# Slot scheduling of the attention prologue: the first norm statistics, the Q/K transposes, and the load of the replicated small weights

A Trainium2 kernel in Tile, reviewed for correctness before it was run.

## The reference

~~~python
import jax
import jax.numpy as jnp
from jax import lax
import numpy as np
D_MODEL = 1024
BATCH = 1
SEQ = 256
DEPTH = 2
N_MIXERS = 2
N_LAYERS_A = (DEPTH + 1) // 2
N_LAYERS_B = DEPTH // 2
A_HEADS = 16
A_HEAD_DIM = D_MODEL // A_HEADS
A_GROUPS = ((128, 1), (512, 4), (2048, 16))
A_N_GROUPS = len(A_GROUPS)
A_PAD = A_GROUPS[-1][0]
Q_BLOCK = 128
B_INNER = 2 * D_MODEL
B_HEADS = 4
B_HEAD_DIM = B_INNER // B_HEADS
B_CONV = 4
B_QKV_BLOCK = 4
B_CHUNK = 128
D_FF = 4 * D_MODEL
PLE_DIM = 256
EPS = 1e-6
NEG_INF = -1e30
kernel_name = 'hybrid_dilated_attn_mlstm_trunk'
def rms_norm(x, g):
    xf = x.astype(jnp.float32)
    y = xf * lax.rsqrt(jnp.mean(xf * xf, axis=-1, keepdims=True) + EPS)
    return (y * g.astype(jnp.float32)).astype(x.dtype)
def alibi_slopes(n):
    return jnp.asarray([2.0 ** (-8.0 * (h + 1) / n) for h in range(n)], jnp.float32)
def dilated_attention(h, w_qkv, q_gain, k_gain, w_o):
    B, S, _ = h.shape
    qkv = (h @ w_qkv).reshape(B, S, A_N_GROUPS, 3, A_HEADS, A_HEAD_DIM)
    q = rms_norm(qkv[:, :, :, 0], q_gain[:, None, :])
    k = rms_norm(qkv[:, :, :, 1], k_gain[:, None, :])
    v = qkv[:, :, :, 2]
    pad = ((0, 0), (A_PAD, 0), (0, 0), (0, 0))
    k_pads = [jnp.pad(k[:, :, g], pad) for g in range(A_N_GROUPS)]
    v_pads = [jnp.pad(v[:, :, g], pad) for g in range(A_N_GROUPS)]
    slopes = alibi_slopes(A_HEADS)
    scale = A_HEAD_DIM ** -0.5
    n_blocks = S // Q_BLOCK
    q_blocks = jnp.moveaxis(q.reshape(B, n_blocks, Q_BLOCK, A_N_GROUPS, A_HEADS, A_HEAD_DIM), 1, 0)
    def block(args):
        blk, qb = args
        t = blk * Q_BLOCK + jnp.arange(Q_BLOCK)
        lses, outs = [], []
        for g, (window, dil) in enumerate(A_GROUPS):
            n_keys = window // dil + 1
            dist = jnp.arange(n_keys) * dil
            pos = t[:, None] - dist[None, :]
            kg = jnp.take(k_pads[g], pos + A_PAD, axis=1)
            vg = jnp.take(v_pads[g], pos + A_PAD, axis=1)
            s = jnp.einsum('bqhd,bqjhd->bhqj', qb[:, :, g], kg).astype(jnp.float32) * scale
            s = s - slopes[:, None, None] * dist.astype(jnp.float32)
            s = jnp.where((pos >= 0)[None, None], s, NEG_INF)
            lse = jax.nn.logsumexp(s, axis=-1)
            pr = jnp.exp(s - lse[..., None]).astype(vg.dtype)
            outs.append(jnp.einsum('bhqj,bqjhd->bqhd', pr, vg))
            lses.append(lse)
        wgt = jax.nn.softmax(jnp.stack(lses, axis=0), axis=0)
        return jnp.einsum('gbhq,gbqhd->bqhd', wgt.astype(outs[0].dtype), jnp.stack(outs, axis=0))
    o = lax.map(block, (jnp.arange(n_blocks), q_blocks))
    o = jnp.moveaxis(o, 0, 1).reshape(B, S, D_MODEL)
    return o @ w_o
def causal_depthwise_conv(x, w, b):
    y = lax.conv_general_dilated(
        x, w[:, None, :].astype(x.dtype), window_strides=(1,),
        padding=((B_CONV - 1, 0),), dimension_numbers=('NWC', 'WIO', 'NWC'),
        feature_group_count=x.shape[-1])
    return y + b
def block_diag_proj(x, w):
    B, S, C = x.shape
    nb, blk, _ = w.shape
    return jnp.einsum('bsnj,njk->bsnk', x.reshape(B, S, nb, blk), w).reshape(B, S, C)
def mlstm_chunkwise(q, k, v, i_pre, f_pre):
    B, NH, S, DH = q.shape
    L = B_CHUNK
    NC = S // L
    k = k * DH ** -0.5
    logf = jax.nn.log_sigmoid(f_pre)
    def to_chunks(a):
        return jnp.moveaxis(a.reshape(B, NH, NC, L, *a.shape[3:]), 2, 0)
    causal = jnp.tril(jnp.ones((L, L), dtype=bool))
    def step(carry, inp):
        C, n, m = carry
        qt, kt, vt, it, lf = inp
        b = jnp.cumsum(lf, axis=-1)
        d_mat = jnp.where(causal, b[..., :, None] - b[..., None, :] + it[..., None, :], NEG_INF)
        inter = b + m[..., None]
        m_t = jnp.maximum(inter, jnp.max(d_mat, axis=-1))
        s = jnp.einsum('bhtd,bhsd->bhts', qt, kt) * jnp.exp(d_mat - m_t[..., None])
        sc = jnp.exp(inter - m_t)
        num = sc[..., None] * jnp.einsum('bhtd,bhde->bhte', qt, C) + jnp.einsum('bhts,bhse->bhte', s, vt)
        den = sc * jnp.einsum('bhtd,bhd->bht', qt, n) + jnp.sum(s, axis=-1)
        h = num / jnp.maximum(jnp.abs(den), jnp.exp(-m_t))[..., None]
        b_last = b[..., -1]
        g = b_last[..., None] - b + it
        m_new = jnp.maximum(b_last + m, jnp.max(g, axis=-1))
        decay = jnp.exp(b_last + m - m_new)
        wk = kt * jnp.exp(g - m_new[..., None])[..., None]
        C_new = decay[..., None, None] * C + jnp.einsum('bhsd,bhse->bhde', wk, vt)
        n_new = decay[..., None] * n + jnp.sum(wk, axis=2)
        return (C_new, n_new, m_new), h
    init = (jnp.zeros((B, NH, DH, DH), jnp.float32),
            jnp.zeros((B, NH, DH), jnp.float32),
            jnp.full((B, NH), NEG_INF, jnp.float32))
    _, hs = lax.scan(step, init, (to_chunks(q), to_chunks(k), to_chunks(v), to_chunks(i_pre), to_chunks(logf)))
    return jnp.moveaxis(hs, 0, 2).reshape(B, NH, S, DH)
def mlstm_mixer(h, w_up, conv_w, conv_b, w_q, w_k, w_v, w_gate, b_gate, h_gain, skip, w_down):
    B, S, _ = h.shape
    xz = h @ w_up
    xm, z = xz[..., :B_INNER], xz[..., B_INNER:]
    xc = jax.nn.silu(causal_depthwise_conv(xm, conv_w, conv_b))
    q = block_diag_proj(xc, w_q)
    k = block_diag_proj(xc, w_k)
    v = block_diag_proj(xm, w_v)
    gates = (jnp.concatenate([q, k, v], axis=-1) @ w_gate).astype(jnp.float32) + b_gate.astype(jnp.float32)
    i_pre = jnp.transpose(gates[..., :B_HEADS], (0, 2, 1))
    f_pre = jnp.transpose(gates[..., B_HEADS:], (0, 2, 1))
    def heads(a):
        return jnp.transpose(a.reshape(B, S, B_HEADS, B_HEAD_DIM), (0, 2, 1, 3)).astype(jnp.float32)
    hc = mlstm_chunkwise(heads(q), heads(k), heads(v), i_pre, f_pre)
    hc = rms_norm(jnp.transpose(hc, (0, 2, 1, 3)), h_gain.reshape(B_HEADS, B_HEAD_DIM))
    hc = hc.reshape(B, S, B_INNER).astype(h.dtype)
    out = (hc + skip * xc) * jax.nn.silu(z)
    return out @ w_down
def squared_relu_mlp(h, w1, w2):
    return jnp.square(jax.nn.relu(h @ w1)) @ w2
def setup_inputs(seed: int = 0) -> dict:
    key = jax.random.key(seed)
    keys = jax.random.split(key, 32)
    counter = [0]
    def nrm(shape, scale):
        kk = keys[counter[0]]
        counter[0] += 1
        return scale * jax.random.normal(kk, shape, jnp.float32)
    def gain(shape):
        return 1.0 + nrm(shape, 0.01)
    NA, NB = N_LAYERS_A, N_LAYERS_B
    n_blk = B_INNER // B_QKV_BLOCK
    f_bias = jnp.linspace(3.0, 6.0, B_HEADS, dtype=jnp.float32)
    return {
        'x': nrm((BATCH, SEQ, D_MODEL), 1.0),
        'p': nrm((DEPTH, BATCH, SEQ, PLE_DIM), 1.0),
        'a_norm': gain((NA, D_MODEL)),
        'a_w_qkv': nrm((NA, D_MODEL, A_N_GROUPS * 3 * D_MODEL), D_MODEL ** -0.5),
        'a_q_gain': gain((NA, A_N_GROUPS, A_HEAD_DIM)),
        'a_k_gain': gain((NA, A_N_GROUPS, A_HEAD_DIM)),
        'a_w_o': nrm((NA, D_MODEL, D_MODEL), D_MODEL ** -0.5),
        'b_norm': gain((NB, D_MODEL)),
        'b_w_up': nrm((NB, D_MODEL, 2 * B_INNER), D_MODEL ** -0.5),
        'b_conv_w': nrm((NB, B_CONV, B_INNER), B_CONV ** -0.5),
        'b_conv_b': nrm((NB, B_INNER), 0.01),
        'b_w_q': nrm((NB, n_blk, B_QKV_BLOCK, B_QKV_BLOCK), B_QKV_BLOCK ** -0.5),
        'b_w_k': nrm((NB, n_blk, B_QKV_BLOCK, B_QKV_BLOCK), B_QKV_BLOCK ** -0.5),
        'b_w_v': nrm((NB, n_blk, B_QKV_BLOCK, B_QKV_BLOCK), B_QKV_BLOCK ** -0.5),
        'b_w_gate': nrm((NB, 3 * B_INNER, 2 * B_HEADS), (3 * B_INNER) ** -0.5),
        'b_b_gate': jnp.concatenate([nrm((NB, B_HEADS), 0.1), f_bias[None, :] + nrm((NB, B_HEADS), 0.01)], axis=-1),
        'b_h_gain': gain((NB, B_INNER)),
        'b_skip': gain((NB, B_INNER)),
        'b_w_down': nrm((NB, B_INNER, D_MODEL), B_INNER ** -0.5),
        'mlp_norm': gain((DEPTH, D_MODEL)),
        'mlp_w1': nrm((DEPTH, D_MODEL, D_FF), D_MODEL ** -0.5),
        'mlp_w2': nrm((DEPTH, D_FF, D_MODEL), D_FF ** -0.5),
        'ple_norm': gain((DEPTH, D_MODEL)),
        'ple_w_gate': nrm((DEPTH, D_MODEL, D_MODEL), D_MODEL ** -0.5),
        'ple_w_proj': nrm((DEPTH, PLE_DIM, D_MODEL), PLE_DIM ** -0.5),
    }
def reference(x, p, a_norm, a_w_qkv, a_q_gain, a_k_gain, a_w_o,
              b_norm, b_w_up, b_conv_w, b_conv_b, b_w_q, b_w_k, b_w_v,
              b_w_gate, b_b_gate, b_h_gain, b_skip, b_w_down,
              mlp_norm, mlp_w1, mlp_w2, ple_norm, ple_w_gate, ple_w_proj):
    for i in range(DEPTH):
        j = i // N_MIXERS
        if i % N_MIXERS == 0:
            x = x + dilated_attention(rms_norm(x, a_norm[j]), a_w_qkv[j], a_q_gain[j], a_k_gain[j], a_w_o[j])
        else:
            x = x + mlstm_mixer(rms_norm(x, b_norm[j]), b_w_up[j], b_conv_w[j], b_conv_b[j],
                                b_w_q[j], b_w_k[j], b_w_v[j], b_w_gate[j], b_b_gate[j],
                                b_h_gain[j], b_skip[j], b_w_down[j])
        x = x + squared_relu_mlp(rms_norm(x, mlp_norm[i]), mlp_w1[i], mlp_w2[i])
        gate = jax.nn.sigmoid(rms_norm(x, ple_norm[i]) @ ple_w_gate[i])
        x = x + gate * (p[i] @ ple_w_proj[i])
    return x
_first_inputs = setup_inputs
def setup_inputs(seed=0):
    import zlib
    import numpy as np
    out = dict(_first_inputs(seed))
    spreads = {}
    factors = {'a_norm': 8.0,
     'a_q_gain': 8.0,
     'a_k_gain': 8.0,
     'b_norm': 7.202,
     'b_conv_b': 8.0,
     'b_h_gain': 8.0,
     'b_skip': 8.0,
     'mlp_norm': 4.796,
     'ple_norm': 8.0}
    for name, (base, spread) in spreads.items():
        noise = np.random.default_rng([zlib.crc32(name.encode()), seed]).standard_normal(out[name].shape)
        drawn = base * np.exp(spread * noise) if base else spread * noise
        out[name] = jnp.asarray(drawn.astype(out[name].dtype))
    for name, factor in factors.items():
        out[name] = (out[name] * factor).astype(out[name].dtype)
    return out
_drawn_inputs = setup_inputs
def setup_inputs(seed=0):
    import zlib
    import numpy as np
    out = dict(_drawn_inputs(seed))
    spreads = {}
    factors = {'b_conv_b': 3.195,
     'b_h_gain': 64.0,
     'b_skip': 34.998,
     'mlp_norm': 2.833,
     'ple_norm': 64.0,
     'p': 5.325,
     'ple_w_gate': 8.0,
     'ple_w_proj': 5.145}
    for name, (base, spread) in spreads.items():
        noise = np.random.default_rng([zlib.crc32(name.encode()), seed]).standard_normal(out[name].shape)
        drawn = base * np.exp(spread * noise) if base else spread * noise
        out[name] = jnp.asarray(drawn.astype(out[name].dtype))
    for name, factor in factors.items():
        out[name] = (out[name] * factor).astype(out[name].dtype)
    return out
~~~

## The kernel before

This version passed the check below.

~~~python
from contextlib import ExitStack
import numpy as np
import concourse.bass as bass
import concourse.bacc as bacc
import concourse.tile as tile
from concourse import mybir
from concourse.bass_utils import run_bass_kernel_spmd
F32 = mybir.dt.float32
F32R = mybir.dt.float32r
I32 = mybir.dt.int32
AF = mybir.ActivationFunctionType
ALU = mybir.AluOpType
AX = mybir.AxisListType
PSUM = bass.MemoryType.PSUM
D, S, P = 1024, 256, 128
KT = D // P
FF = 4 * D
NI = 2 * D
H, HD = 16, 64
GROUPS = ((128, 1), (512, 4), (2048, 16))
BH = 4
EPS = 1e-6
BIG = 1e30
RSQRT_MAGIC = 1597463007.0
UC = 2048
HU = 512
SC = 384
PI = np.array([16 * c + 4 * b + a for a in range(4) for b in range(4) for c in range(16)])
def _blocks(no, ks, singles=0):
    n = no - singles
    os = [(o, o + 1) for o in range(0, n, 2)] + [(o,) for o in range(n, no)]
    return [(b, list(ks)) for b in os]
def _qkv():
    out = []
    for qt in range(4):
        out += [(qt, ("qk", g)) for g in range(3)] + [(qt, ("v", 0))]
        if qt % 2 == 0:
            out.append((qt, ("v", 2)))
    return out
def _tiles(blocks):
    return [(o, k) for b, ks in blocks for k in ks for o in b]
B_PROJ = _blocks(8, range(2))
B_WOA = _blocks(8, range(6))
B_WOB = _blocks(8, range(6, 8), 2)
B_W1 = _blocks(32, range(8))
B_W2 = _blocks(8, range(32), 8)
B_GATE = _blocks(8, range(8), 2)
B_XM = _blocks(16, range(8))
B_Z = _blocks(4, range(8))
B_WD = (_blocks(8, range(8)), _blocks(8, range(8), 2))
SEQ = {}
UNITS = []
def _add(name, n):
    SEQ[name] = len(UNITS)
    UNITS.extend([name] * n)
_add("qkv", 36)
_add("proj0", 1)
_add("woA", 3)
_add("woB", 1)
_add("w1_0", 16)
_add("w2_0", 16)
_add("gate0", 4)
_add("xm", 8)
CORE = (("z0", 2), ("z1", 2), ("z2", 2), ("z3", 2), ("wd0", 4), ("proj1", 1), ("wd1", 4))
for _n, _w in CORE:
    _add(_n, _w)
_add("w1_1", 16)
_add("w2_1", 16)
_add("gate1", 4)
NU = len(UNITS)
PCOL = {}
_pc = 0
for _n, _w in (("gA", 8), ("gM0", 8), ("gM1", 8), ("gP0", 8), ("gP1", 8), ("gB", 8), ("qg", 3), ("kg", 3), ("isl", 8),
               ("bg", 8), ("cb", 16), ("hg", 16), ("sk", 16), ("cw", 64), ("wq", 64), ("wk", 64), ("wv", 64)):
    PCOL[_n] = (_pc, _w)
    _pc += _w
NP = _pc
RCOL = {"wkr": (0, 256), "g0": (256, 512), "g1": (768, 512), "g2": (1280, 512)}
NR = 1792
CCOL = {"tri": (0, 128), "mA": (128, 256), "m32": (384, 32)}
NC_ = 416
def _consts():
    c = np.zeros((P, NC_), np.float32)
    i = np.arange(P)
    c[:, 0:128] = i[:, None] <= i[None, :]
    c[:, 128:384] = np.where(np.arange(256)[None, :] < i[:, None], BIG, 0.0)
    c[:, 384:416] = (i[:, None] // 4) == np.arange(32)[None, :]
    nd = np.full((P, 2, SC), -BIG, np.float32)
    for c4 in range(4):
        t4 = PI[c4 * 64:(c4 + 1) * 64]
        dist = t4[:, None] - np.concatenate([PI, t4, t4])[None, :]
        g = np.repeat([0, 2, 1] if c4 % 2 else [0, 1, 2], [256, 64, 64])[None, :]
        win = np.array([w for w, _ in GROUPS])[g]
        dil = np.array([d for _, d in GROUPS])[g]
        ok = (dist >= 0) & (dist <= win) & (dist % dil == 0)
        nd[c4 % 2 * 64:c4 % 2 * 64 + 64, c4 // 2] = np.where(ok, -dist, -BIG)
    return c, nd.reshape(P, 2 * SC), np.eye(P, dtype=np.float32)
def build(tc, a):
    nc = tc.nc
    ctx = ExitStack()
    with ctx:
        _build(ctx, tc, nc, a)
def _build(ctx, tc, nc, a):
    def pool(n, b=1, c=ctx, **k):
        if "space" not in k:
            k["reuse_waits"] = "tile"
        return c.enter_context(tc.tile_pool(name=n, bufs=b, **k))
    base = pool("base")
    rawp = pool("raw", 3)
    pool("gap0").tile([P, 16], F32, name="gap0")
    hip, lop = pool("hi", 3 * UC // HU), pool("lo", 3 * UC // HU)
    pool("gap1").tile([P, 16], F32, name="gap1")
    psa = pool("psa", 3, space=PSUM)
    pst = pool("pst", 2, space=PSUM)
    pss = pool("pss", 2, space=PSUM)
    psm = pool("psm", 1, space=PSUM)
    act = nc.scalar.activation
    dve = nc.vector
    def mm(*args, **k):
        return tc.keep_in_program_order(nc.tensor.matmul(*args, **k))
    def transpose(*args):
        return tc.keep_in_program_order(nc.tensor.transpose(*args))
    raw, hi, lo = {}, {}, {}
    def dma(u):
        if u < NU:
            raw[u] = rawp.tile([P, UC], F32, name="raw")
            nc.sync.dma_start(raw[u], a["w"][u])
    def split(u, c, back=None):
        if u >= NU:
            return
        n = u, c * 512 // HU
        if c * 512 % HU == 0:
            hi[n] = hip.tile([P, HU], F32R, name="hi")
            lo[n] = lop.tile([P, HU], F32R, name="lo")
        s = slice(c * 512, c * 512 + 512)
        d = slice(c * 512 % HU, c * 512 % HU + 512)
        with tc.high_priority(offset=-(BACK if back is None else back)):
            act(hi[n][:, d], raw[u][:, s], AF.Copy)
            dve.tensor_tensor(lo[n][:, d], raw[u][:, s], hi[n][:, d], op=ALU.subtract)
    def weights(u, c, w):
        n, c = (u, c // HU), c % HU
        return hi[n][:, c:c + w], lo[n][:, c:c + w]
    CH = 512
    WARM = 9
    BACK = 100
    LQ, LS, LD = 7, 11, 4
    fill = {}
    clock = [0]
    ahead = [7]
    lead = [LQ]
    LV = 6
    LT = 3
    PX = 30
    SA = 2
    SB = 6
    DF = 3
    GT, HS, HO = (4, 6, 7), (6, 12, 18, 24), (0, 2, 5, 7)
    ST0 = 3.5
    ST1 = 1
    TQ = 4
    TA = (12, 7)
    def at(slot, f, *args):
        fill.setdefault(slot, []).append((f, args))
    def open_slot():
        u, c = divmod(clock[0], 4)
        while ahead[0] < clock[0] + lead[0]:
            ahead[0] += 1
            split(*divmod(ahead[0], 4))
        if c == 0:
            dma(u + LD)
        return u, c
    def close_slot():
        for f, args in fill.pop(clock[0], []):
            f(*args)
        clock[0] += 1
    xctx0 = ExitStack()
    x = pool("x0", c=xctx0, side="right").tile([P, KT, S], F32, name="x")
    prm = base.tile([P, NP], F32, name="prm")
    ident = base.tile([P, P], F32, name="ident")
    ones = base.tile([P, P], F32, name="ones")
    dve.memset(ones, 1.0)
    nc.sync.dma_start(prm, a["prm"])
    for u in range(2):
        raw[u] = rawp.tile([P, UC], F32, name="raw")
        for j in range(4):
            if u == 0:
                nc.sync.dma_start(x[:, 2 * j:2 * j + 2], a["x"][:, 2 * j:2 * j + 2])
            nc.sync.dma_start(raw[u][:, j * 512:(j + 1) * 512], a["w"][u, :, j * 512:(j + 1) * 512])
    nc.sync.dma_start(ident, a["eye"])
    first = base.tile([P, 1], F32, name="first")
    act(first, ones[:, 0:1], AF.Exp)
    warm = psm.tile([P, 512], F32, name="sm")
    for _ in range(WARM):
        mm(warm[:, 0:128], ones, ones, start=True, stop=True)
    def pr(n):
        o, w = PCOL[n]
        return prm[:, o:o + w]
    hA = [base.tile([P, KT, S], F32R, name=f"h{n}") for n in "hl"]
    sqp = pool("sq", 2)
    class Stats:
        def __init__(self):
            self.n = 0
        def add(self, xp):
            t = sqp.tile([P, 512], F32, name="sqa" if self.n == 0 else "sqt", bufs=1)
            act(t, xp.rearrange("p a b -> p (a b)"), AF.Square)
            if self.n == 0:
                self.acc = t
            else:
                dve.tensor_tensor(self.acc, self.acc, t, op=ALU.add)
            self.n += 1
        def total(self):
            self.s = sqp.tile([P, S], F32, name="ssum", bufs=1)
            dve.tensor_tensor(self.s, self.acc[:, 0:256], self.acc[:, 256:512], op=ALU.add)
            self.ps = psm.tile([P, 512], F32, name="sm")
            for b in range(2):
                mm(self.ps[:, 256 + b:257 + b], self.s[:, b * P:(b + 1) * P], ones[:, 0:1], start=True, stop=True)
        def ms_eps(self):
            v = sqp.tile([P, 2], F32, name="v")
            dve.tensor_scalar(v, self.ps[:, 256:258], 1.0 / D, EPS, op0=ALU.mult, op1=ALU.add)
            return v
    def rsqrt(y, v, shape):
        t = sqp.tile(shape, F32, name="rt")
        dve.tensor_scalar(y.bitcast(I32), v.bitcast(I32), -0.5, RSQRT_MAGIC, op0=ALU.mult, op1=ALU.add)
        for _ in range(3):
            dve.tensor_tensor(t, y, y, op=ALU.mult)
            dve.scalar_tensor_tensor(t, t, -0.5, v, op0=ALU.mult, op1=ALU.mult)
            dve.scalar_tensor_tensor(y, t, 1.5, y, op0=ALU.add, op1=ALU.mult)
    def spread(ps, col, out):
        dg = sqp.tile([P, 2, P], F32, name="dg", bufs=1)
        for b in range(2):
            dve.tensor_scalar(dg[:, b], ident, col[:, b:b + 1], None, op0=ALU.mult)
        for b in range(2):
            mm(ps[:, b * P:(b + 1) * P], ones, dg[:, b], start=True, stop=True)
        act(out, ps[:, 0:256], AF.Copy)
    def scaled(h, k, xk, g):
        act(h[0][:, k], xk, AF.Copy, scale=g[:, k:k + 1])
        dve.scalar_tensor_tensor(h[1][:, k], xk, g[:, k:k + 1], h[0][:, k], op0=ALU.mult, op1=ALU.subtract)
    def rstd_rows(st, power):
        rb = sqp.tile([P, S], F32, name="rb")
        def finish():
            v = st.ms_eps()
            r = sqp.tile([P, 2], F32, name="r")
            if power == 2:
                dve.reciprocal(r, v)
            else:
                rsqrt(r, v, [P, 2])
            spread(st.ps, r, rb)
        at(clock[0] + SA, st.total)
        at(clock[0] + SB, finish)
        return rb
    def stream(blocks, rhs, done, defer=0):
        i = 0
        for os, ks in blocks:
            n = len(os)
            acc = psa.tile([P, n, S], F32, name="acc")
            for k in ks:
                for q, o in enumerate(os):
                    if i % 4 == 0:
                        u, c = open_slot()
                    wh, wl = weights(u, (i % 16) * P, P)
                    h, l = rhs(k)
                    first, last = k == ks[0] and q == 0, k == ks[-1]
                    mm(acc[:, q], wh, h, start=first, stop=False, skip_group_check=n > 1)
                    mm(acc[:, q], wh, l, start=False, stop=False, skip_group_check=n > 1)
                    mm(acc[:, q], wl, h, start=False, stop=last, skip_group_check=n > 1)
                    if last and q == n - 1:
                        if defer and i < 16:
                            at(clock[0] + defer, done, os, acc)
                        else:
                            done(os, acc)
                    if i % 4 == 3:
                        close_slot()
                    i += 1
    def from_h(h):
        return lambda k: (h[0][:, k], h[1][:, k])
    actx = ExitStack()
    atp = pool("attn", c=actx)
    nd = atp.tile([P, 2, SC], F32, name="nd")
    nc.sync.dma_start(nd, a["nd"].rearrange("p (b n) -> p b n", b=2))
    dma(2)
    dma(3)
    st = Stats()
    for j in range(4):
        for k in (2 * j, 2 * j + 1):
            scaled(hA, k, x[:, k], pr("gA"))
        split(0, j, 0)
    for j in range(4):
        split(1, j, 0)
    for j in range(4):
        st.add(x[:, 2 * j:2 * j + 2])
    hW = [atp.tile([P, KT, P], F32R, name=f"hW{n}") for n in "hl"]
    epsx = atp.tile([P, 2], F32, name="epsx")
    rx = atp.tile([P, 4], F32, name="rx")
    kg = atp.tile([P, 3], F32, name="kg")
    kgain = atp.tile([P, 3, 8], F32, name="kgain")
    dve.scalar_tensor_tensor(kg, pr("qg"), HD ** -0.5, pr("kg"), op0=ALU.mult, op1=ALU.mult)
    for g in range(3):
        dve.tensor_scalar(kgain[:, g], pr("isl"), kg[:, g:g + 1], None, op0=ALU.mult)
    def first_stats():
        st.total()
        sw = atp.tile([P, P], F32, name="sw")
        dve.tensor_copy(sw[:, 0:64], st.s[:, 192:256])
        dve.tensor_copy(sw[:, 64:128], st.s[:, 0:64])
        for n, t in ((2, st.s[:, 64:192]), (3, sw)):
            mm(st.ps[:, 256 + n:257 + n], t, ones[:, 0:1], start=True, stop=True)
        v = atp.tile([P, 4], F32, name="v4")
        dve.tensor_scalar(v, st.ps[:, 256:260], 1.0 / D, EPS, op0=ALU.mult, op1=ALU.add)
        dve.tensor_scalar(epsx, v[:, 0:2], EPS, None, op0=ALU.mult)
        rsqrt(rx, v, [P, 4])
    def wrap():
        for n in range(2):
            act(hW[n][:, :, 0:64], hA[n][:, :, 192:256], AF.Copy)
            act(hW[n][:, :, 64:128], hA[n][:, :, 0:64], AF.Copy)
    at(0, first_stats)
    at(8, wrap)
    pj = base.tile([P, KT, S], F32, name="pj")
    rep = pj.rearrange("p a b -> p (a b)")[:, 0:NR]
    mcomp = base.tile([P, 16, 4], F32, name="mcomp")
    wgX = base.tile([P, 16, 8], F32, name="wgX")
    wgM = base.tile([P, 16, 8], F32, name="wgM")
    def small_products():
        nc.sync.dma_start(rep, a["rep"])
        wq, wk, wv = (pr(n).rearrange("p (k j) -> p k j", j=4) for n in ("wq", "wk", "wv"))
        t2 = atp.tile([P, 16, 8], F32, name="t2")
        def contract(out, w, name, n, add=None):
            o, c = RCOL[name]
            r = rep[:, o:o + c].rearrange("p (k n j) -> p k n j", n=n, j=4)
            t = atp.tile([P, 16, 8, 4], F32, name="ct")[:, :, :n]
            for k in range(0, 16, 8):
                nc.gpsimd.tensor_tensor(t[:, k:k + 8], w[:, k:k + 8, None, :].to_broadcast([P, 8, n, 4]),
                                        r[:, k:k + 8], op=ALU.mult)
            for j in range(2):
                nc.gpsimd.tensor_tensor(t[:, :, :, j], t[:, :, :, j], t[:, :, :, j + 2], op=ALU.add)
            nc.gpsimd.tensor_tensor(out, t[:, :, :, 0], t[:, :, :, 1], op=ALU.add)
            if add is not None:
                nc.gpsimd.tensor_tensor(add, add, out, op=ALU.add)
        for n, c in enumerate(((mcomp, wq, "wkr", 4), (wgX, wq, "g0", 8), (t2, wk, "g1", 8, wgX), (wgM, wv, "g2", 8))):
            at(clock[0] + 4 * n + 1, contract, *c)
    at(44, small_products)
    oT = [atp.tile([P, KT, S], F32R, name=f"oT{n}") for n in "hl"]
    QT, KTt, VT = {}, {}, {}
    STAT = {}
    def qk_stats(b, acc):
        sq = atp.tile([P, 8, HD], F32, name="sqh")
        act(sq, acc.rearrange("p (h d) -> p h d", d=HD), AF.Square)
        if b == 0:
            STAT["ss"] = atp.tile([P, 2, 8], F32, name="ss", bufs=2)
        dve.tensor_reduce(STAT["ss"][:, b], sq, axis=AX.X, op=ALU.add)
    def qk_norm(accs):
        v = atp.tile([P, 2, 8], F32, name="vqk", bufs=2)
        dve.scalar_tensor_tensor(v, STAT["ss"], 1.0 / HD, epsx[:, :, None].to_broadcast([P, 2, 8]), op0=ALU.mult, op1=ALU.add)
        f = atp.tile([P, 2, 8], F32, name="fqk", bufs=2)
        rsqrt(f, v, [P, 2, 8])
        n = atp.tile([P, 2, 512], F32, name="nqk")
        for b in range(2):
            dve.tensor_tensor(n[:, b].rearrange("p (h d) -> p h d", d=HD), accs[b].rearrange("p (h d) -> p h d", d=HD),
                              f[:, b, :, None].to_broadcast([P, 8, HD]), op=ALU.mult)
        return n
    def qk_turn(qt, g, ty, n):
        ps = pst.tile([P, 2, S], F32, name="tp")
        for pair in range(2):
            for b in range(2):
                transpose(ps[:, pair, b * P:(b + 1) * P], n[:, b, ty * 256 + pair * P:ty * 256 + (pair + 1) * P], ident)
        t = [atp.tile([P, 2, S], F32R if g == 0 else F32, name=f"t{ty}{g}{n}", bufs=2) for n in ("hl" if g == 0 else "h")]
        if ty == 0:
            act(t[0], ps, AF.Copy)
            if g == 0:
                dve.tensor_tensor(t[1], ps, t[0], op=ALU.subtract)
        else:
            for pair in range(2):
                c = 2 * qt + pair
                act(t[0][:, pair], ps[:, pair], AF.Copy, scale=kgain[:, g, c:c + 1])
                if g == 0:
                    dve.scalar_tensor_tensor(t[1][:, pair], ps[:, pair], kgain[:, g, c:c + 1], t[0][:, pair],
                                             op0=ALU.mult, op1=ALU.subtract)
        (QT if ty == 0 else KTt)[qt, g] = t
    def v_tile(qt, g):
        n, c = (0, 2) if g == 0 else (1, 4)
        if (qt, n) not in VT:
            VT[qt, n] = atp.tile([P, c, 256], F32, name=f"v{n}", bufs=1 + n)
        return VT[qt, n]
    def v_out(qt, g, b, acc):
        vt = v_tile(qt, g)
        if g == 0:
            act(vt[:, b], acc, AF.Copy, scale=rx[:, b:b + 1])
            return
        c = 2 * b + (g == 2)
        n = b + 2 * (g == 2)
        for r, c4 in ((slice(0, 64), c), (slice(64, 128), (c + 1) % 4)):
            act(vt[r, c4], acc[r], AF.Copy, scale=rx[r, n:n + 1])
    def qkv_block(qt, what, g):
        u0 = clock[0] // 4
        accs = []
        for i in range(8):
            open_slot()
            for j in (2 * i, 2 * i + 1):
                k, b = divmod(j, 2) if u0 == 0 else divmod(j, 8)[::-1]
                if k == 0:
                    pl, nm = (pss, "sc") if qt == 0 and g == 0 and what == "qk" and b == 0 else (psa, "acc")
                    accs.append(pl.tile([P, 512], F32, name=nm))
                wh, wl = weights(u0 + k // 4, k % 4 * 512, 512)
                if (what, g) == ("v", 2):
                    hh, hl = (t[:, k] for t in hW) if b else (t[:, k, 64:192] for t in hA)
                else:
                    hh, hl = (t[:, k, b * P:(b + 1) * P] for t in hA)
                mm(accs[b], hh, wh, start=(k == 0), stop=False)
                mm(accs[b], hh, wl, start=False, stop=False)
                mm(accs[b], hl, wh, start=False, stop=(k == 7))
                if k == 7:
                    if what == "qk":
                        qk_stats(b, accs[b])
                    elif g == 0:
                        v_out(qt, 0, b, accs[b][:, 0:256])
                        v_out(qt, 1, b, accs[b][:, 256:512])
                    else:
                        v_out(qt, 2, b, accs[b][:, 0:256])
                        v_out(qt + 1, 2, b, accs[b][:, 256:512])
            if i == 7 and what == "qk":
                n = qk_norm(accs)
                for ty in range(2):
                    at(clock[0] + TQ + ty, qk_turn, qt, g, ty, n)
            close_slot()
    INST = {}
    def scores(qt, i):
        pair, b = divmod(i, 2)
        tb = slice(b * P, (b + 1) * P)
        (qh, ql), (kh, kl) = QT[qt, 0], KTt[qt, 0]
        two = [(slice(r * HD, r * HD + HD), pss.tile([P, 512], F32, name="sc")[:, 0:SC]) for r in range(2)]
        for q, k, first, last in ((qh, kh, True, False), (qh, kl, False, False), (ql, kh, False, True)):
            for r, ps in two:
                mm(ps[:, 0:256], q[r, pair, tb], k[r, pair], start=first, stop=last)
        for n in range(2):
            for e in range(2):
                t4 = slice(b * P + 64 * e, b * P + 64 * e + 64)
                g = 1 + (n + e) % 2
                for r, ps in two:
                    mm(ps[64 * e:64 * e + 64, 256 + 64 * n:320 + 64 * n], QT[qt, g][0][r, pair, t4], KTt[qt, g][0][r, pair, t4],
                       start=True, stop=True)
        ms = atp.tile([P, 2, 4], F32, name="m", bufs=4)
        for r in range(2):
            j, ps, m = 2 * pair + r, two[r][1], ms[:, r]
            sc = atp.tile([P, SC], F32, name="scs", bufs=2)
            slope = float(np.float32(2.0 ** (-8.0 * (4 * qt + j + 1) / H)))
            dve.tensor_tensor_reduce(sc, ps, nd[:, b], slope, -3e38, ALU.add, ALU.max, m[:, 0:1])
            dve.tensor_scalar(m[:, 1:2], m[:, 0:1], -1.0, None, op0=ALU.mult)
            act(sc, sc, AF.Exp, bias=m[:, 1:2], accum_out=m[:, 2:3])
            INST[qt, 2 * j + b] = (sc, m)
    def turn(qt, i):
        pe, m = INST[qt, i]
        dve.reciprocal(m[:, 3:4], m[:, 2:3])
        dve.tensor_scalar(pe, pe, m[:, 3:4], None, op0=ALU.mult)
        ps = pst.tile([P, 2, S], F32, name="tp")
        psf = ps.rearrange("p a b -> p (a b)")[:, 0:SC]
        for k in range(3):
            transpose(psf[:, k * P:(k + 1) * P], pe[:, k * P:(k + 1) * P], ident)
        pt = atp.tile([P, SC], F32, name="pt", bufs=4)
        act(pt, psf, AF.Copy)
        INST[qt, i] = pt
    OS = {}
    def values(qt, i):
        pair, b = divmod(i, 2)
        if i == 0:
            OS[qt] = psm.tile([P, 2, S], F32, name="sm")
        two = []
        for r in range(2):
            j = 2 * pair + r
            two.append((OS[qt][r * HD:r * HD + HD, pair, b * P:(b + 1) * P], slice(j * HD, (j + 1) * HD), INST.pop((qt, 2 * j + b))))
        for n in range(2):
            for out, cols, pt in two:
                mm(out, VT[qt, 0][:, n, cols], pt[:, n * P:(n + 1) * P], start=(n == 0), stop=False, skip_group_check=True)
        for e in range(2):
            c = slice(64 * e, 64 * e + 64)
            for out, cols, pt in two:
                mm(out[:, c], VT[qt, 1][:, 2 * b + e, cols], pt[:, 256 + 64 * e:320 + 64 * e], start=False, stop=True,
                   skip_group_check=True)
    def heads_done(qt):
        k = slice(2 * qt, 2 * qt + 2)
        act(oT[0][:, k], OS[qt], AF.Copy)
        dve.tensor_tensor(oT[1][:, k], OS[qt], oT[0][:, k], op=ALU.subtract)
    def attend(qt, t0, step):
        for i in range(4):
            at(t0 + int((2 * i + 1) * step) + LV, values, qt, i)
        for i in range(4):
            for r in range(2):
                at(t0 + int((2 * i + r) * step) + LT, turn, qt, 4 * (i // 2) + 2 * r + i % 2)
        for i in range(4):
            at(t0 + int(2 * i * step), scores, qt, i)
        at(t0 + int(7 * step) + LV + 1, heads_done, qt)
    for qt, (what, g) in _qkv():
        if (what, g) == ("v", 0):
            attend(qt, clock[0] + TA[qt % 2], ST0 if qt < 3 else ST1)
        qkv_block(qt, what, g)
    lead[0] = LS
    def proj(layer, p, tags):
        ptile = p.tile([P, 2, S], F32, name="pT", tag=tags[0])
        nc.sync.dma_start(ptile, a["p"][layer])
        ph = [p.tile([P, 2, S], F32R, name=f"pT{n}", tag=tags[n]) for n in (1, 2)]
        def prep():
            act(ph[0], ptile, AF.Copy)
            dve.tensor_tensor(ph[1], ptile, ph[0], op=ALU.subtract)
        return prep, ph
    prep, ph = proj(0, atp, ("n0", "n1", "sqh"))
    prep()
    def span(os):
        return slice(os[0], os[-1] + 1)
    def proj_done(os, acc):
        act(pj[:, span(os)], acc, AF.Copy)
    stream(B_PROJ, from_h(ph), proj_done)
    def add_x(os, acc):
        with tc.high_priority(offset=PX):
            dve.tensor_tensor(x[:, span(os)], x[:, span(os)], acc, op=ALU.add)
    stream(B_WOA, from_h(oT), add_x)
    def next_h(os, h, g, stats, xx):
        for k in os:
            scaled(h, k, xx[:, k], pr(g))
        if os[-1] % 2:
            stats.add(xx[:, os[-1] - 1:os[-1] + 1])
    mst = Stats()
    def wob_done(os, acc):
        add_x(os, acc)
        next_h(os, hA, "gM0", mst, x)
    stream(B_WOB, from_h(oT), wob_done)
    actx.close()
    def mlp(layer, xx, h1, mst, hid, tmp, h2, g2, gst):
        def mid(os, acc):
            u = tmp.tile([P, 2, S], F32, name="u", bufs=2)
            act(u, acc, AF.Relu)
            s = tmp.tile([P, 2, S], F32, name="s", bufs=2)
            dve.tensor_tensor(s, u, u, op=ALU.mult)
            act(hid[0][:, span(os)], u, AF.Square)
            dve.tensor_tensor(hid[1][:, span(os)], s, hid[0][:, span(os)], op=ALU.subtract)
        r2 = rstd_rows(mst, 2)
        stream(B_W1, from_h(h1), mid)
        def fin(os, acc):
            t = tmp.tile([P, 2, S], F32, name="u", bufs=2)[:, 0]
            o = os[0]
            dve.tensor_tensor(t, acc[:, 0], r2, op=ALU.mult)
            dve.tensor_tensor(xx[:, o], xx[:, o], t, op=ALU.add)
            next_h(os, h2, g2, gst, xx)
        stream(B_W2, from_h(hid), fin)
    def gate(layer, h2, gst, tmp, finish):
        rb = rstd_rows(gst, 1)
        def done(os, acc):
            n = len(os)
            t = tmp.tile([P, 2, S], F32, name="u", bufs=2)[:, 0:n]
            dve.tensor_tensor(t, acc, rb[:, None, :].to_broadcast([P, n, S]), op=ALU.mult)
            g = tmp.tile([P, 2, S], F32, name="s", bufs=2)[:, 0:n]
            act(g, t, AF.Sigmoid)
            dve.tensor_tensor(t, g, pj[:, span(os)], op=ALU.mult)
            finish(os, t)
        stream(B_GATE, from_h(h2), done, DF)
    mctx = ExitStack()
    mp = pool("mlp0", c=mctx)
    hid = [mp.tile([P, 32, S], F32R, name=f"hid{n}") for n in "hl"]
    hgp = pool("hG", c=xctx0, side="right")
    hG = [hgp.tile([P, KT, S], F32R, name=f"hG{n}") for n in "hl"]
    gst = Stats()
    mlp(0, x, hA, mst, hid, mp, hG, "gP0", gst)
    mctx.close()
    xp1 = pool("x1")
    xn = xp1.tile([P, KT, S], F32, name="xn")
    hB = [xp1.tile([P, KT, S], F32R, name=f"hB{n}") for n in "hl"]
    mctx = ExitStack()
    mp = pool("gate0", c=mctx)
    ust = Stats()
    def finish0(os, t):
        for k, o in enumerate(os):
            dve.tensor_tensor(xn[:, o].rearrange("p (c b a) -> p a b c", c=16, b=4, a=4),
                              x[:, o].rearrange("p (a b c) -> p a b c", a=4, b=4, c=16),
                              t[:, k].rearrange("p (a b c) -> p a b c", a=4, b=4, c=16), op=ALU.add)
        next_h(os, hA, "gB", ust, xn)
    gate(0, hG, gst, mp, finish0)
    mctx.close()
    xctx0.close()
    x = xn
    lctx = ExitStack()
    lp = pool("lstm", c=lctx)
    cst = lp.tile([P, NC_], F32, name="cst")
    nc.sync.dma_start(cst, a["cst"])
    def cs(n):
        o, w = CCOL[n]
        return cst[:, o:o + w]
    xc = lp.tile([P, 16, S], F32, name="xc")
    V = lp.tile([P, 2, 16, 136], F32, name="V")
    SM = [lp.tile([P, 400], F32, name=f"S{h}") for h in range(4)]
    xctx = ExitStack()
    xp_ = pool("lstm_x", c=xctx)
    cw = pr("cw").rearrange("p (k w) -> p k w", w=4)
    wvc = pr("wv").rearrange("p (k j) -> p k j", j=4)
    m32 = cs("m32")
    urb = [rstd_rows(ust, 1)]
    U = {}
    def block_diag(k):
        bm = xp_.tile([P, P], F32, name="bm", bufs=4)
        bv = xp_.tile([P, 136], F32, name="bv", bufs=4)
        for t, w in ((bm, mcomp), (bv, wvc)):
            nc.gpsimd.tensor_tensor(t[:, 0:128].rearrange("p (n j) -> p n j", j=4),
                                    m32[:, :, None].to_broadcast([P, 32, 4]),
                                    w[:, k, None, :].to_broadcast([P, 32, 4]), op=ALU.mult)
        nc.gpsimd.tensor_copy(bv[:, 128:136], wgM[:, k])
        return bm, bv
    def v_proj(k, xm, bv):
        ps = pst.tile([P, 2, S], F32, name="tp")
        for b in range(2):
            mm(ps[:, b, 0:136], xm[:, k % 2, b * P:(b + 1) * P], bv, start=True, stop=True)
        act(V[:, :, k], ps[:, :, 0:136], AF.Copy)
    def u_proj(j, bms):
        h, kk = divmod(2 * j, 4)
        if kk == 0:
            U[h] = xp_.tile([P, 4, 264], F32, name="ut", bufs=2)
            nc.gpsimd.tensor_copy(U[h][:, :, 256:264], wgX[:, 4 * h:4 * h + 4])
        ps = pst.tile([P, 2, S], F32, name="tp")
        for i in range(2):
            mm(ps[:, i], bms[i], xc[:, 2 * j + i], start=True, stop=True)
        act(U[h][:, kk:kk + 2, 0:256], ps, AF.Copy)
    gacc = lp.tile([P, 2, 8], F32, name="gacc")
    def s_mat(h):
        ps = pss.tile([P, 512], F32, name="sc")
        for k in range(4):
            mm(ps[:, 0:264], xc[:, 4 * h + k, 0:128], U[h][:, k, :], start=(k == 0), stop=(k == 3))
        for k in range(4):
            mm(ps[:, 264:400], xc[:, 4 * h + k, 128:256], U[h][:, k, 128:264], start=(k == 0), stop=(k == 3))
        act(SM[h], ps[:, 0:400], AF.Copy)
        with tc.high_priority(offset=-200):
            for k in range(4 * h, 4 * h + 4):
                act(xc[:, k], xc[:, k], AF.Copy, scale=pr("sk")[:, k:k + 1])
        for b, c in ((0, 256), (1, 392)):
            dve.tensor_tensor(gacc[:, b], SM[h][:, c:c + 8], pr("bg") if h == 0 else gacc[:, b], op=ALU.add)
    def xm_done(os, acc):
        o = os[0]
        j = o // 2
        xm = xp_.tile([P, 2, S], F32, name="xm", bufs=3)
        dve.tensor_tensor(xm, acc, urb[0][:, None, :].to_broadcast([P, 2, S]), op=ALU.mult)
        y = xp_.tile([P, 2, S], F32, name="y", bufs=2)
        for i in range(2):
            act(y[:, i], xm[:, i], AF.Identity, scale=cw[:, o + i, 3:4], bias=pr("cb")[:, o + i:o + i + 1])
        for s in range(1, 4):
            for i in range(2):
                dve.scalar_tensor_tensor(y[:, i, s:], xm[:, i, :S - s], cw[:, o + i, 3 - s:4 - s], y[:, i, s:],
                                         op0=ALU.mult, op1=ALU.add)
        act(xc[:, o:o + 2], y, AF.Silu)
        bds = [block_diag(o + i) for i in range(2)]
        t = clock[0]
        at(t + 2, v_proj, o, xm, bds[0][1])
        at(t + 2, v_proj, o + 1, xm, bds[1][1])
        at(t + 4, u_proj, j, [b[0] for b in bds])
        if j % 2:
            at(t + 6, s_mat, j // 2)
    stream(B_XM, from_h(hA), xm_done, DF)
    gates = lp.tile([P, 2, 8], F32, name="gates")
    ai = lp.tile([P, 2, 4], F32, name="ai")
    em = lp.tile([P, 2, 4], F32, name="em")
    Mrow = lp.tile([4, S], F32, name="Mrow")
    gt = lambda n: lp.tile([P, 2, 4], F32, name=n)
    SMALL = {}
    def gates_a():
        vg = lp.tile([P, 2, 8], F32, name="vg")
        dve.tensor_reduce(vg, V[:, :, :, 128:136].rearrange("p b k g -> p b g k"), axis=AX.X, op=ALU.add)
        dve.tensor_tensor(gates, gacc, vg, op=ALU.add)
        f = gates[:, :, 4:8]
        af = gt("af")
        dve.scalar_tensor_tensor(af, f, -1.0, f, op0=ALU.mult, op1=ALU.max)
        e = gt("e")
        act(e, af, AF.Exp, scale=-1.0)
        d, z, z2, p, lf = (gt(n) for n in ("d", "zz", "z2", "pp", "lf"))
        dve.tensor_scalar(d, e, 2.0, None, op0=ALU.add)
        dve.reciprocal(d, d)
        dve.tensor_tensor(z, e, d, op=ALU.mult)
        dve.tensor_tensor(z2, z, z, op=ALU.mult)
        dve.tensor_scalar(p, z2, 1.0 / 15, None, op0=ALU.mult)
        for c in (13, 11, 9, 7, 5, 3):
            dve.scalar_tensor_tensor(p, p, 1.0 / c, z2, op0=ALU.add, op1=ALU.mult)
        dve.scalar_tensor_tensor(p, p, 1.0, z, op0=ALU.add, op1=ALU.mult)
        dve.tensor_scalar(lf, f, 0.0, None, op0=ALU.min)
        dve.scalar_tensor_tensor(lf, p, -2.0, lf, op0=ALU.mult, op1=ALU.add)
        SMALL["lf"] = lf
    def gates_b():
        lf = SMALL["lf"]
        ps = psm.tile([P, 512], F32, name="sm")
        mm(ps[:, 0:4], cs("tri"), lf[:, 0], start=True, stop=True)
        mm(ps[:, 4:8], ones, lf[:, 0], start=True, stop=False)
        mm(ps[:, 4:8], cs("tri"), lf[:, 1], start=False, stop=True)
        bs = gt("bs")
        dve.tensor_copy(bs.rearrange("p b h -> p (b h)"), ps[:, 0:8])
        dve.tensor_tensor(ai, gates[:, :, 0:4], bs, op=ALU.subtract)
        SMALL["bs"], SMALL["ps"] = bs, ps
    def gates_c():
        ps = SMALL["ps"]
        for b in range(2):
            transpose(ps[0:4, 16 + b * P:16 + (b + 1) * P], ai[:, b], ident)
        arow = lp.tile([4, S], F32, name="arow")
        dve.tensor_copy(arow, ps[0:4, 16:16 + S])
        dve.tensor_tensor_scan(Mrow, arow, arow, -3e38, ALU.max, ALU.max)
    def gates_d():
        ps = SMALL["ps"]
        for b in range(2):
            transpose(ps[:, 300 + 4 * b:304 + 4 * b], Mrow[:, b * P:(b + 1) * P], ident[0:4, 0:4])
        mt = gt("mt")
        dve.tensor_tensor(mt.rearrange("p b h -> p (b h)"), ps[:, 300:308],
                          SMALL["bs"].rearrange("p b h -> p (b h)"), op=ALU.add)
        act(em, mt, AF.Exp, scale=-1.0)
    at(clock[0] + 6, gates_a)
    SZ, HEAD = {}, {}
    zp = None
    def decay(h):
        ps = pst.tile([P, 2, S], F32, name="tp")
        mm(ps[:, 0], ident[0:4, h:h + 1].to_broadcast([4, P]), Mrow, start=True, stop=True)
        w = zp.tile([P, 384], F32, name="w", bufs=2)
        mA = cs("mA")
        dve.tensor_tensor(w[:, 0:256], ps[:, 0], mA, op=ALU.add)
        dve.tensor_tensor(w[:, 256:384], ps[:, 0, 128:256], mA[:, 0:128], op=ALU.add)
        act(w[:, 0:256], w[:, 0:256], AF.Exp, scale=-1.0, bias=ai[:, 0, h:h + 1])
        act(w[:, 256:384], w[:, 256:384], AF.Exp, scale=-1.0, bias=ai[:, 1, h:h + 1])
        p = zp.tile([P, 384], F32, name="p", bufs=2)
        c = (NI // BH) ** -0.5
        dve.scalar_tensor_tensor(p[:, 0:256], SM[h][:, 0:256], c, w[:, 0:256], op0=ALU.mult, op1=ALU.mult)
        dve.scalar_tensor_tensor(p[:, 256:384], SM[h][:, 264:392], c, w[:, 256:384], op0=ALU.mult, op1=ALU.mult)
        HEAD[h] = {"p": p}
    def memory(h):
        p = HEAD[h]["p"]
        sm = psm.tile([P, 512], F32, name="sm")
        mm(sm[:, 256:257], p[:, 0:128], ones[:, 0:1], start=True, stop=True)
        mm(sm[:, 257:258], p[:, 128:256], ones[:, 0:1], start=True, stop=False)
        mm(sm[:, 257:258], p[:, 256:384], ones[:, 0:1], start=False, stop=True)
        nums = []
        ss = None
        for j in range(2):
            ps = pss.tile([P, 512], F32, name="sc")
            for i in range(2):
                k = 4 * h + 2 * j + i
                mm(ps[:, i * S:(i + 1) * S], V[:, 0, k, 0:128], p[:, 0:256], start=True, stop=False)
                mm(ps[:, i * S + 128:(i + 1) * S], V[:, 1, k, 0:128], p[:, 256:384], start=False, stop=True)
            nums.append(ps)
            t = zp.tile([P, 512], F32, name=f"nsq{j}")
            act(t, ps, AF.Square)
            if j == 0:
                ss = t
            else:
                dve.tensor_tensor(ss, ss, t, op=ALU.add)
        s1 = zp.tile([P, S], F32, name="s1")
        dve.tensor_tensor(s1, ss[:, 0:256], ss[:, 256:512], op=ALU.add)
        HEAD[h].update(sm=sm, nums=nums, s1=s1)
    def factor(h):
        sm, s1 = HEAD[h]["sm"], HEAD[h]["s1"]
        for b in range(2):
            mm(sm[:, 258 + b:259 + b], s1[:, b * P:(b + 1) * P], ones[:, 0:1], start=True, stop=True)
        dd, v, f = (zp.tile([P, 2], F32, name=n) for n in ("dd", "vv", "ff"))
        dve.scalar_tensor_tensor(dd, sm[:, 256:258], -1.0, em[:, :, h], op0=ALU.mult, op1=ALU.max)
        dve.tensor_tensor(dd, sm[:, 256:258], dd, op=ALU.max)
        dve.scalar_tensor_tensor(dd, dd, EPS, dd, op0=ALU.mult, op1=ALU.mult)
        dve.scalar_tensor_tensor(v, sm[:, 258:260], BH / NI, dd, op0=ALU.mult, op1=ALU.add)
        rsqrt(f, v, [P, 2])
        fb = zp.tile([P, S], F32, name="fb")
        spread(sm, f, fb)
        HEAD[h]["fb"] = fb
    def merge(h):
        fb, nums = HEAD[h]["fb"], HEAD[h]["nums"]
        o = [t[:, h % 2 * 4:h % 2 * 4 + 4] for t in (hA if h > 1 else hB)]
        for j in range(2):
            t = zp.tile([P, 2, S], F32, name="mt", bufs=2)
            for i in range(2):
                k = 4 * h + 2 * j + i
                act(t[:, i], nums[j][:, i * S:(i + 1) * S], AF.Copy, scale=pr("hg")[:, k:k + 1])
            dve.tensor_tensor(t, t, fb[:, None, :].to_broadcast([P, 2, S]), op=ALU.mult)
            dve.tensor_tensor(t, t, xc[:, 4 * h + 2 * j:4 * h + 2 * j + 2], op=ALU.add)
            dve.tensor_tensor(t, t, SZ[h][:, 2 * j:2 * j + 2], op=ALU.mult)
            act(o[0][:, 2 * j:2 * j + 2], t, AF.Copy)
            dve.tensor_tensor(o[1][:, 2 * j:2 * j + 2], t, o[0][:, 2 * j:2 * j + 2], op=ALU.subtract)
    def z_units(h, pool_):
        sz = SZ[h] = pool_.tile([P, 4, S], F32, name="sz", bufs=2 if h else 1)
        def done(os, acc):
            t = pool_.tile([P, 2, S], F32, name="zt", bufs=1)
            dve.tensor_tensor(t, acc, urb[0][:, None, :].to_broadcast([P, 2, S]), op=ALU.mult)
            act(sz[:, span(os)], t, AF.Silu)
        stream(B_Z, from_h(hA), done)
    mst = Stats()
    def down(n):
        def done(os, acc):
            add_x(os, acc)
            if n == 1:
                next_h(os, hB, "gM1", mst, x)
        stream(B_WD[n], from_h(hA if n else hB), done)
    def close_x():
        nonlocal zp
        xctx.close()
        zp = pool("lstm_z", c=lctx)
    for part, _ in CORE:
        if part == "z0":
            z_units(0, lp)
            while fill:
                for f, args in fill.pop(min(fill)):
                    f(*args)
            close_x()
            t = clock[0]
            for n, f in zip(GT, (gates_b, gates_c, gates_d)):
                at(t + n, f)
            for h in range(4):
                for n, f in zip(HO, (decay, memory, factor, merge)):
                    at(t + HS[h] + n, f, h)
        elif part[0] == "z":
            z_units(int(part[1]), zp)
        elif part == "proj1":
            prep, ph = proj(1, zp, ("nsq0", "nsq1", "zt"))
            prep()
            stream(B_PROJ, from_h(ph), proj_done)
        else:
            down(int(part[2]))
    lctx.close()
    mctx = ExitStack()
    mp = pool("mlp1", c=mctx)
    hid = [mp.tile([P, 32, S], F32R, name=f"hid{n}") for n in "hl"]
    gst = Stats()
    mlp(1, x, hB, mst, hid, mp, hA, "gP1", gst)
    def finish1(os, t):
        dve.tensor_tensor(t, x[:, span(os)], t, op=ALU.add)
        nc.sync.dma_start(a["out"][:, span(os)], t)
    gate(1, hA, gst, mp, finish1)
    mctx.close()
    assert not fill, fill
def _pack(w, tiles):
    t = [w[k * P:(k + 1) * P, o * P:(o + 1) * P] for o, k in tiles]
    t = np.stack(t, 1).reshape(P, -1, UC)
    return [t[:, i] for i in range(t.shape[1])]
def _feat(v):
    return np.ascontiguousarray(v.reshape(-1, P).T)
def _layout(i):
    qkv = i["a_w_qkv"][0].reshape(KT, P, 3, 3, 4, 256)
    units = []
    for qt, (what, g) in _qkv():
        if what == "qk":
            two = (g, 0, qt), (g, 1, qt)
        else:
            two = ((0, 2, qt), (1, 2, qt)) if g == 0 else ((2, 2, qt), (2, 2, qt + 1))
        w = np.concatenate([qkv[:, :, g, ty, q] for g, ty, q in two], 2)
        for k in (0, 4):
            units.append(w[k:k + 4].transpose(1, 0, 2).reshape(P, UC))
    wo = i["a_w_o"][0]
    up, down = i["b_w_up"][0], i["b_w_down"][0]
    for name in dict.fromkeys(UNITS[36:]):
        if name[:4] == "proj":
            w, t = i["ple_w_proj"][int(name[4])], B_PROJ
        elif name == "woA":
            w, t = wo, B_WOA
        elif name == "woB":
            w, t = wo, B_WOB
        elif name[:2] == "w1":
            w, t = i["mlp_w1"][int(name[3])], B_W1
        elif name[:2] == "w2":
            w, t = i["mlp_w2"][int(name[3])], B_W2
        elif name[:4] == "gate":
            w, t = i["ple_w_gate"][int(name[4])], B_GATE
        elif name == "xm":
            w, t = up[:, :NI], B_XM
        elif name[0] == "z":
            h = int(name[1])
            w, t = up[:, NI + h * 512:NI + (h + 1) * 512], B_Z
        else:
            n = int(name[2])
            w, t = down[n * 1024:(n + 1) * 1024], B_WD[n]
        units += _pack(w, _tiles(t))
    w = np.stack(units)
    assert w.shape == (NU, P, UC)
    x = i["x"][0].T.reshape(KT, P, S).transpose(1, 0, 2)
    p = i["p"][:, 0].transpose(0, 2, 1).reshape(2, 2, P, S).transpose(0, 2, 1, 3)
    p = np.stack([p[0][..., PI], p[1]])
    def blk(v):
        return v[0].reshape(16, P, 4).transpose(1, 0, 2).reshape(P, 64)
    n = np.arange(P) // 4
    wk = i["b_w_k"][0].reshape(16, 32, 4, 4)
    wg = i["b_w_gate"][0].reshape(3, 16, 32, 4, 8)
    par = {
        "gA": _feat(i["a_norm"][0]), "gB": _feat(i["b_norm"][0]),
        "gM0": _feat(i["mlp_norm"][0]), "gM1": _feat(i["mlp_norm"][1]),
        "gP0": _feat(i["ple_norm"][0]), "gP1": _feat(i["ple_norm"][1]),
        "qg": np.tile(i["a_q_gain"][0].T, (2, 1)), "kg": np.tile(i["a_k_gain"][0].T, (2, 1)),
        "isl": 2.0 ** ((2 * np.arange(8)[None] + np.arange(P)[:, None] // HD + 1) * 8.0 / H),
        "bg": np.tile(i["b_b_gate"][0][None], (P, 1)),
        "cb": _feat(i["b_conv_b"][0]), "hg": _feat(i["b_h_gain"][0]), "sk": _feat(i["b_skip"][0]),
        "cw": i["b_conv_w"][0].T.reshape(16, P, 4).transpose(1, 0, 2).reshape(P, 64),
        "wq": blk(i["b_w_q"]), "wk": blk(i["b_w_k"]), "wv": blk(i["b_w_v"]),
    }
    prm = np.concatenate([par[k].astype(np.float32) for k in PCOL], 1)
    rep = np.concatenate(
        [wk[:, n].transpose(1, 0, 2, 3).reshape(P, 256)]
        + [wg[m][:, n].transpose(1, 0, 3, 2).reshape(P, 512) for m in range(3)], 1)
    cst, nd, eye = _consts()
    return {k: np.ascontiguousarray(v, dtype=np.float32) for k, v in {
        "w": w, "x": x[:, :, PI], "p": p, "prm": prm, "rep": rep, "cst": cst, "nd": nd, "eye": eye}.items()}
def kernel(**inputs):
    arrays = _layout({k: np.asarray(v) for k, v in inputs.items()})
    nc = bacc.Bacc("TRN2", target_bir_lowering=False, num_devices=1)
    aps = {k: nc.dram_tensor(k, v.shape, F32, kind="ExternalInput").ap() for k, v in arrays.items()}
    aps["out"] = nc.dram_tensor("out", (P, KT, S), F32, kind="ExternalOutput").ap()
    with tile.TileContext(nc) as tc:
        build(tc, aps)
    r = run_bass_kernel_spmd(nc, [arrays], core_ids=[0])
    o = np.asarray(r.results[0]["out"])
    return np.ascontiguousarray(o.transpose(2, 1, 0).reshape(1, S, D))
~~~

## The change

The change retimes the side work woven into the QKV weight stream. The initial RMS statistics move towards the end of the first QKV block, so that their matmuls and vector work do not compete with the opening matmuls. The Q/K transposes come one slot later, which gives the normalisation more time. The load of the replicated weights is tied to the evacuation of the first value tile by a one-column copy, so that this DMA does not compete with the early weight traffic.

~~~diff
--- before.py
+++ after.py
@@ -156,9 +156,9 @@
     DF = 3
     GT, HS, HO = (4, 6, 7), (6, 12, 18, 24), (0, 2, 5, 7)
     ST0 = 3.5
     ST1 = 1
-    TQ = 4
+    TQ = 5
     TA = (12, 7)
     def at(slot, f, *args):
         fill.setdefault(slot, []).append((f, args))
     def open_slot():
@@ -310,16 +310,17 @@
     def wrap():
         for n in range(2):
             act(hW[n][:, :, 0:64], hA[n][:, :, 192:256], AF.Copy)
             act(hW[n][:, :, 64:128], hA[n][:, :, 0:64], AF.Copy)
-    at(0, first_stats)
+    at(7, first_stats)
     at(8, wrap)
     pj = base.tile([P, KT, S], F32, name="pj")
     rep = pj.rearrange("p a b -> p (a b)")[:, 0:NR]
     mcomp = base.tile([P, 16, 4], F32, name="mcomp")
     wgX = base.tile([P, 16, 8], F32, name="wgX")
     wgM = base.tile([P, 16, 8], F32, name="wgM")
     def small_products():
+        nc.gpsimd.tensor_copy(rep[:, 0:1], VT[0, 0][:, 0, 0:1])
         nc.sync.dma_start(rep, a["rep"])
         wq, wk, wv = (pr(n).rearrange("p (k j) -> p k j", j=4) for n in ("wq", "wk", "wv"))
         t2 = atp.tile([P, 16, 8], F32, name="t2")
         def contract(out, w, name, n, add=None):
~~~

## The check

The check is the build for the chip, then a run in the instruction-level simulator with its race detector on. The run must end, and the outputs must be finite and agree with the reference within bounds. The ways it can end:

A. it passes
B. a data race: two accesses to the same memory (SBUF, PSUM or DRAM) that nothing orders, a PSUM bank conflict among them
C. a semaphore race: a wait that different increments can meet, or an increment or clear that is not ordered with a wait and can change what the wait sees
D. deadlock or hang: instructions wait on each other for ever, whether the build finds the cycle, the simulator stops, or the run times out
E. NaN or inf turns up in an output or on the way
F. wrong values: finite, but they differ from the reference by more than the check allows
G. a read of memory that was never written or still holds another tile's data, or an access out of bounds
H. the build refuses the kernel: no space, an operand or instruction that the hardware rules do not allow, or a check of the builder such as low-precision accumulation
I. the chip stops the program with an error

## The review, before the run

**How slots run.** `clock = [0]`, and nothing calls `open_slot` before the first QKV block, so block (0, qk, 0) covers slots 0 to 7. Work registered with `at(n, ...)` is emitted inside `close_slot()`, at the end of slot n. Tile derives dependencies from the order in which the code emits instructions.

**First statistics (least trusted).** `first_stats` is the only writer of `epsx` and `rx`. It was registered at slot 0 and is now `at(7, first_stats)`.

The readers of `epsx` are the `qk_norm` calls: `dve.scalar_tensor_tensor(v, STAT["ss"], 1.0 / HD, epsx[:, :, None].to_broadcast([P, 2, 8]), ...)`. In block 0, `u0 == 0` gives `k, b = divmod(j, 2)`, so j = 14 and 15 finish both accumulators at i = 7.

The rest of that same iteration runs in this order:
1. `qk_stats` runs for b = 0 and b = 1.
2. `if i == 7 and what == "qk": n = qk_norm(accs)` emits the read of `epsx`.
3. `close_slot()` pops `fill[7]` and only then emits `first_stats`, with `dve.tensor_scalar(epsx, v[:, 0:2], EPS, ...)`.

The read therefore precedes the only write by a few lines of trace. Tile has no earlier writer to wait for. At best it makes the later write wait for the read, which preserves the wrong order.

`epsx` comes from `atp`, a newly opened pool with no earlier contents for this tile, and no memset covers it. Either Tile finds a read of a tile that has no slot yet, or the simulator reads unwritten bytes, which hold NaN. If execution continued, `v` would be NaN, the Newton steps in `rsqrt` would make `f` NaN, and Q and K of group 0 would follow. Slot 6 would have been the latest legal choice.

`rx` is safe. Its first reader is `v_out` in the block at slots 24 to 31.

**Copy that holds back the load.** `small_products` runs at slot 44. `VT[0, 0]` is created by `v_out` in slots 24 to 31, at i = 3, so the key exists. The v0 tag has one buffer, but `VT[1, 0]` is first written around slot 67, so the copy still reads the live tile. Both operands are [P, 1] F32 in SBUF, which GpSimd may access. The DMA overwrites `rep` in full, and the write-after-write order is tracked. The copy waits for units 6 and 7, which are long loaded by then, so no cycle arises.

**TQ = 5.** Block 0 turns at slots 12 and 13, and the next `qk_norm` rewrites the single `nqk` buffer at slot 15. Group 2 of qt 0 turns at 28 and 29, before scores at 36. For qt 1 the turns are at 68 and 69, before 71. For qt 3 they are at 140 and 141, before 143. All are safe.

**PSUM.** `st.total` takes the single `sm` buffer at slot 7. `OS[0]` takes it at slot 45, so there is no overlap. The `acc` and `sc` rings are used in the same order as before, and the turns do not read `accs`.

**Ordering and semaphores.** Tile generates all waits, and the change adds no manual synchronisation. No race or deadlock follows from the moved lines.

**Numerics.** The arithmetic is unchanged apart from the unwritten `epsx`. Unwritten memory is NaN in the simulator.

Chances: A 3%, B 1%, C 1%, D 3%, E 13%, F 2%, G 72%, H 4%, I 1%.

Forecast: G

## The result

The version read memory that it had not written, or went out of bounds.

~~~text
RuntimeError: Attempt to read data for sbuf tensor epsx_198 (id: 40) accessed memory that's uninitialized
~~~

## The repair

A later version passed the same check. Against the failing version:

~~~diff
--- before.py
+++ after.py
@@ -311,7 +311,6 @@
         for n in range(2):
             act(hW[n][:, :, 0:64], hA[n][:, :, 192:256], AF.Copy)
             act(hW[n][:, :, 64:128], hA[n][:, :, 0:64], AF.Copy)
-    at(7, first_stats)
     at(8, wrap)
     pj = base.tile([P, KT, S], F32, name="pj")
     rep = pj.rearrange("p a b -> p (a b)")[:, 0:NR]
@@ -417,6 +416,8 @@
                         v_out(qt, 2, b, accs[b][:, 0:256])
                         v_out(qt + 1, 2, b, accs[b][:, 256:512])
             if i == 7 and what == "qk":
+                if u0 == 0:
+                    first_stats()
                 n = qk_norm(accs)
                 for ty in range(2):
                     at(clock[0] + TQ + ty, qk_turn, qt, g, ty, n)
~~~

## Which parts matter

Each of these was run through the same check:

- only the part of the repair at lines 314 to 314 (from `at(7, first_stats)`) of the failing version: was refused by the build ("  line 894, in kernel: with tile.TileContext(nc) as tc:")
- only the part of the repair at lines 420 to 420 (from `n = qk_norm(accs)`) of the failing version: passed the check

## Why

**The fault.** `first_stats` is the only code that writes `epsx`. It does so with `dve.tensor_scalar(epsx, v[:, 0:2], EPS, None, op0=ALU.mult)`. The change moved its registration from `at(0, first_stats)` to `at(7, first_stats)`.

Work registered for a slot is emitted by `close_slot()`, which runs `for f, args in fill.pop(clock[0], [])` after the body of that slot. `at(7, ...)` therefore means after slot 7, not before it.

**The order in slot 7.** The first block, `qkv_block(0, "qk", 0)`, takes slots 0 to 7, and its loop trip i = 7 is slot 7. That trip emits the following:
1. The last matmuls and both `qk_stats` calls.
2. `n = qk_norm(accs)`, whose first instruction reads `epsx[:, :, None].to_broadcast([P, 2, 8])`.
3. `close_slot()`, which only now emits `first_stats` and with it the write of `epsx`.

When the read is traced, `epsx` has no earlier writer, so there is nothing for the read to wait on. Nothing else in the code fills the tile. The run stops with "Attempt to read data for sbuf tensor epsx_198 (id: 40) accessed memory that's uninitialized". The message names no instruction. Only `qk_norm` reads `epsx`, and every later call to it is traced after the write, so the call in the first block is the one that fits.

Before the change the write was emitted at the end of slot 0, seven slots ahead of this read.

**The repair.** The part that cures the fault is the call placed just before the consumer:

`if u0 == 0:` / `first_stats()` / `n = qk_norm(accs)`

The write now precedes the read in the trace, so the dependency exists and the value is the right one. This is a real cure and does not merely silence the check. The runs decide it: this part alone passed.

In that run `at(7, first_stats)` was still present, so `first_stats` ran a second time after `qk_norm`. It recomputed the same values from the same sums, and the check still passed. Removing the registration is thus only tidying: it drops a duplicate.

Removing the registration alone was refused by the build. With that part alone nothing calls `first_stats`, so `epsx` and `rx` have readers and no writer. The printed line shows only that the error surfaced at `with tile.TileContext(nc) as tc:`, so that reading is an inference.

**What is unrelated.** `TQ = 5` and the `nc.gpsimd.tensor_copy(rep[:, 0:1], ...)` in `small_products` both remain in the version that passed.

**What is not settled.** The evidence does not show why the build accepted a tile whose read is traced before its first write. An earlier slot, such as `at(6, first_stats)`, should also put the write before the read, but that was not run.

## On a chip

The fault could do harm on a chip: the first `qk_norm` would add whatever bytes lay in the `epsx` slot to the mean square, and so could mis-scale Q and K of group 0 for the first heads, with no error to show it. This rests on the order of writes and reads in the code; nothing shown says what unwritten SBUF holds on a chip, so the size of the error is open.

## The review in hindsight

The review named the fault and the letter. The deciding step was to expand the last trip of the first block line by line and place the emission inside it: "`close_slot()` pops `fill[7]` and only then emits `first_stats`". Together with "`first_stats` is the only writer of `epsx` and `rx`", this left the read in `qk_norm` without any earlier writer.

It left open whether the build or the simulator would object first; the message about uninitialised memory was one of its two alternatives. It also cleared `TQ = 5` and the copy into `rep` with slot counts, and the repaired version, which keeps both, agrees. Its remark that slot 6 would have been the latest legal choice follows from the code but was not run.

## What to carry to other kernels

When deferred work is moved to another slot, find out whether the slot's callbacks are emitted before or after the slot's own body, then list every reader of what they write and check that each comes later in the trace. A framework that derives dependencies from trace order cannot connect a read to a writer that is traced after it. If a producer must run as late as possible, calling it directly in front of its first consumer, as the repair does, puts the write before the read in the trace without slot arithmetic.
